# Decoder layer: gated linear attention, two convolution branches, gated feed-forward, layer embedding

A Trainium2 kernel in Tile, and a series of changes to it. Each change is traced through the code, then its result is given.

The kernel walks a plan of matmul groups; each group streams weight chunks by DMA into `raws`, and `split_w` splits every chunk into F32R high and low parts on the scalar and vector engines. `products` accumulates three matmuls per tile in `acc` PSUM banks, and each group's `evac` drains them, mostly into rotating SBUF tiles of the tags `t8` (13 slots) and `t4` (5 slots). The attention and convolution work is written as Python generators, which `advance` steps between chunks according to a credit count and `finish` completes before a group that needs them. Semaphores come from the tracked reads and writes of each tile, slots pass on when the last reader of a tile is done, and `tc.issue_after` queues task instructions behind a recent weight split.

## The inputs

The reference program's inputs, by name, type and shape:

~~~text
x: float32 [1, 256, 2048]
p: float32 [1, 1, 256, 256]
g_mix: float32 [1, 2048]
w_in: float32 [1, 2048, 17424]
sc_conv_w: float32 [1, 3, 1024]
sc_conv_b: float32 [1, 1024]
w_sc_out: float32 [1, 1024, 2048]
cf_conv_w: float32 [1, 31, 1024]
cf_conv_b: float32 [1, 1024]
cf_ln_g: float32 [1, 1024]
cf_ln_b: float32 [1, 1024]
w_cf_out: float32 [1, 1024, 2048]
w_gla_gk: float32 [1, 16, 1024]
b_gla_gk: float32 [1, 1024]
g_gla_norm: float32 [1, 512]
w_gla_out: float32 [1, 2048, 2048]
w_o: float32 [1, 2048, 2048]
g_ffn: float32 [1, 2048]
w_gate_up: float32 [1, 2048, 11264]
w_down: float32 [1, 5632, 2048]
g_ple: float32 [1, 2048]
w_ple_gate: float32 [1, 2048, 2048]
w_ple: float32 [1, 256, 2048]
g_final: float32 [2048]
~~~

## The kernel

This version passes the check below.

~~~python
from contextlib import ExitStack
import numpy as np
import concourse.bass as bass
import concourse.tile as tile
from concourse import mybir
from concourse._compat import with_exitstack
from concourse.masks import make_identity
F32 = mybir.dt.float32
F32R = mybir.dt.float32r
I32 = mybir.dt.int32
U8 = mybir.dt.uint8
AF = mybir.ActivationFunctionType
ALU = mybir.AluOpType
AX = mybir.AxisListType
PSUM = bass.MemoryType.PSUM
P = 128
T = 256
D = 2048
NB = 512
EPS = 1e-6
LEVELS = (1, 2, 4, 8, 16, 32, 64)
NL = len(LEVELS)
PREF_DMA = 2
PREF_SPLIT = 2
LAG = 2
SHARE = 0.82
CAP = 2.0
VECS = (
    ("g_mix", 16), ("g_ffn", 16), ("g_ple", 16), ("sc_conv_w", 24), ("sc_conv_b", 8),
    ("cf_conv_w", 248), ("cf_conv_b", 8), ("cf_ln_g", 8), ("cf_ln_b", 8), ("b_gla_gk", 8),
)
NV = sum(n for _, n in VECS)
class Group:
    def __init__(self, w, kts, c0, n, stat, evac, need=(), pre=None, kind="tok", cost=1.3):
        self.w, self.kts, self.c0, self.n = w, list(kts), c0, n
        self.stat, self.evac, self.need, self.pre, self.kind = stat, evac, need, pre, kind
        self.cost = cost
        self.ps = None
        self.held = []
class Chunk:
    def __init__(self, g, ks, first, last):
        self.g, self.ks, self.first, self.last = g, ks, first, last
        self.raw = None
        self.parts = None
@with_exitstack
def kernel_body(
    ctx: ExitStack,
    tc: tile.TileContext,
    x, w_in, w_sc_out, w_cf_out, w_gla_gk, g_gla_norm, w_gla_out, w_o, w_gate_up, w_down,
    w_ple_gate, w_ple, g_final, x_feat, p_feat, vecs, masks, out,
):
    nc = tc.nc
    act, dve, pe = nc.scalar, nc.vector, nc.tensor
    const = ctx.enter_context(tc.tile_pool(name="const", bufs=1))
    raws = ctx.enter_context(tc.tile_pool(name="raws", bufs=5))
    wparts = ctx.enter_context(tc.tile_pool(name="wparts", bufs=5))
    t8 = ctx.enter_context(tc.tile_pool(name="t8", bufs=13))
    t4 = ctx.enter_context(tc.tile_pool(name="t4", bufs=5))
    small = ctx.enter_context(tc.tile_pool(name="small", bufs=2))
    acc = ctx.enter_context(tc.tile_pool(name="acc", bufs=4, space=PSUM))
    misc = ctx.enter_context(tc.tile_pool(name="misc", bufs=4, space=PSUM))
    uid = [0]
    def nm(s):
        uid[0] += 1
        return f"{s}_{uid[0]}"
    def big(name, shape=(P, 8, T), dt=F32):
        return t8.tile(list(shape), dt, tag="t8", name=nm(name))
    def med(name, shape=(P, 2, NB), dt=F32):
        return t4.tile(list(shape), dt, tag="t4", name=nm(name))
    def bank(name, shape=(P, NB)):
        return misc.tile(list(shape), F32, tag="misc", name=nm(name))
    def sm(name, n, tag):
        return small.tile([P, n], F32, tag=tag, name=nm(name))
    def tt(o, a, b, op):
        dve.tensor_tensor(out=o, in0=a, in1=b, op=op)
    def stt(o, a, s, b, op0, op1):
        dve.scalar_tensor_tensor(out=o, in0=a, scalar=s, in1=b, op0=op0, op1=op1)
    def ts(o, a, s1, s2, op0, op1):
        dve.tensor_scalar(out=o, in0=a, scalar1=s1, scalar2=s2, op0=op0, op1=op1)
    def split(hi, lo, src):
        a = act.activation(out=hi, in_=src, func=AF.Copy)
        b = dve.tensor_tensor(out=lo, in0=src, in1=hi.bitcast(F32), op=ALU.subtract)
        return a.ins, b.ins
    vec = const.tile([P, NV], F32, name="vec")
    nc.sync.dma_start(out=vec[:, :16], in_=vecs[:, :16])
    xs = [med(f"x{c}", (P, 4, T)) for c in range(4)]
    vcol = {}
    col0 = 0
    for name, n in VECS:
        vcol[name] = col0
        col0 += n
    def v1(name, k):
        c = vcol[name] + k
        return vec[:, c : c + 1]
    warm = const.tile([P, 1], F32, name="warm")
    dve.memset(warm, 0.0)
    act.activation(out=warm, in_=warm, func=AF.Copy)
    ident = const.tile([P, P], F32, name="ident")
    make_identity(nc, ident)
    flip = const.tile([P, P], F32, name="flip")
    mean_d = const.tile([P, P], F32, name="mean_d")
    nc.gpsimd.memset(mean_d, 1.0 / D)
    mean_c = const.tile([P, P], F32, name="mean_c")
    nc.gpsimd.memset(mean_c, 1.0 / 1024.0)
    ones = const.tile([P, P], F32, name="ones")
    nc.gpsimd.memset(ones, 1.0)
    gnb = const.tile([P, NB], F32, name="gnb")
    lmask = const.tile([P, 2 * NL + 1, P], U8, name="lmask")
    cmask = const.tile([P, T], F32, name="cmask")
    sT = const.tile([P, 2, 4, P], F32, name="sT")
    s10 = const.tile([P, 4, P], F32, name="s10")
    junk = const.tile([P, NB], F32, name="junk")
    siga0 = const.tile([P, 2, 248], F32, name="siga0")
    featT = {}
    chunks = []
    state = {"dma": 0, "split": 0}
    def issue(c):
        g = c.g
        c.raw = []
        for k in c.ks[::2]:
            r = raws.tile([P, 2, g.n], F32, tag="raw", name=nm("raw"))
            if c is chunks[0]:
                for q in range(2):
                    nc.sync.dma_start(out=xs[0][:, k + q, :], in_=x_feat[:, k + q, :])
                    nc.sync.dma_start(out=r[:, q, :], in_=g.w[:, k + q, g.c0 : g.c0 + g.n])
            else:
                nc.sync.dma_start(out=r, in_=g.w[:, k : k + 2, g.c0 : g.c0 + g.n])
            c.raw.append(r)
        if c in chunks[:3]:
            z = chunks.index(c) + 1
            if z == 2:
                nc.sync.dma_start(out=vec[:, 16:], in_=vecs[:, 16:])
            nc.sync.dma_start(out=xs[z], in_=x_feat[:, 4 * z : 4 * z + 4, :])
    def split_w(c):
        c.parts = []
        if c.g.kind == "hold":
            b = big("whold", (P, 2, 4, c.g.n), F32R)
        for a, r in enumerate(c.raw):
            if c.g.kind == "hold":
                hi, lo = (b[:, q, 2 * a : 2 * a + 2, :] for q in range(2))
            else:
                hi = wparts.tile([P, 2, c.g.n], F32R, tag="whi", name=nm("whi"))
                lo = wparts.tile([P, 2, c.g.n], F32R, tag="wlo", name=nm("wlo"))
            if c is chunks[0]:
                for q in range(2):
                    c.g.pre([2 * a + q])
                    split(hi[:, q, :], lo[:, q, :], r[:, q, :])
            else:
                c.ins = split(hi, lo, r)
            c.parts.append((hi, lo))
    deferred = []
    tasks = []
    done = set()
    def defer(i, fn):
        deferred.append((i + LAG, fn))
    credit = [0.0]
    def advance(c):
        tiles = len(c.ks) * c.g.n / NB
        left = SHARE * 1.3 * tiles - 0.57 * tiles - (c.g.cost if c.last else 0.0)
        credit[0] = min(credit[0] + left, CAP)
        after = chunks[state["split"] - 1].ins
        with tc.issue_after(after[0]), tc.issue_after(after[1]):
            while tasks and credit[0] > 0:
                try:
                    credit[0] -= next(tasks[0][1])
                except StopIteration:
                    done.add(tasks.pop(0)[0])
    def add_task(name, gen, front=False):
        tasks.insert(0 if front else len(tasks), (name, gen))
    def finish(name):
        while name not in done:
            for q, (n, gen) in enumerate(tasks):
                if n == name:
                    for _ in gen:
                        pass
                    tasks.pop(q)
                    done.add(name)
                    break
            else:
                raise RuntimeError(name)
    def products(g, c, halves):
        for q, k in enumerate(c.ks):
            shi, slo = g.stat(k)
            whi, wlo = c.parts[q // 2]
            whi, wlo = whi[:, q % 2, :], wlo[:, q % 2, :]
            st = c.first and q == 0
            sp = c.last and q == len(c.ks) - 1
            if g.kind == "feat":
                for m in range(4):
                    o = g.ps[m // 2][:, (m % 2) * T : (m % 2 + 1) * T]
                    ms = slice(m * P, m * P + P)
                    pe.matmul(o, lhsT=whi[:, ms], rhs=shi, start=st and m % 2 == 0, stop=False)
                    pe.matmul(o, lhsT=whi[:, ms], rhs=slo, start=False, stop=False)
                    pe.matmul(o, lhsT=wlo[:, ms], rhs=shi, start=False, stop=sp and m % 2 == 1)
                continue
            for h in halves:
                o = g.ps[h][:, : g.n]
                hs = slice(h * P, h * P + P)
                pe.matmul(o, lhsT=shi[:, hs], rhs=whi, start=st, stop=False)
                pe.matmul(o, lhsT=shi[:, hs], rhs=wlo, start=False, stop=False)
                pe.matmul(o, lhsT=slo[:, hs], rhs=whi, start=False, stop=sp)
    now = [0]
    def run(plan):
        for g in plan:
            for a in range(0, len(g.kts), 4):
                chunks.append(Chunk(g, g.kts[a : a + 4], a == 0, a + 4 >= len(g.kts)))
        while now[0] < len(chunks):
            i = now[0]
            c = chunks[i]
            while state["dma"] < min(len(chunks), i + PREF_DMA + 1):
                issue(chunks[state["dma"]])
                state["dma"] += 1
            while state["split"] < min(len(chunks), i + PREF_SPLIT):
                split_w(chunks[state["split"]])
                state["split"] += 1
            for d in [d for d in deferred if d[0] <= i]:
                deferred.remove(d)
                d[1]()
            g = c.g
            if c.first:
                for name in g.need:
                    finish(name)
                g.ps = [
                    acc.tile([P, NB], F32, tag="acc", name=nm("acc")) for _ in range(2)
                ]
            if g.pre is not None and i > 0:
                g.pre(c.ks)
            if g.kind == "hold":
                products(g, c, (0,))
                g.held.append(c)
                if c.last:
                    g.evac(g, 0)
                    for z in g.held:
                        products(g, z, (1,))
                    g.evac(g, 1)
            else:
                products(g, c, (0, 1))
                if c.last:
                    g.evac(g, i)
            now[0] += 1
            advance(c)
    def newton(y, s, v):
        tt(s, y, y, ALU.mult)
        tt(s, s, v, ALU.mult)
        ts(s, s, -0.5, 1.5, ALU.mult, ALU.add)
        tt(y, y, s, ALU.mult)
    def rsqrt(ss, n, scale, tag):
        v = sm("v", n, tag + "v")
        ts(v, ss, scale, EPS, ALU.mult, ALU.add)
        s = sm("s", n, tag + "s")
        act.activation(out=s, in_=v, func=AF.Sqrt)
        y = sm("y", n, tag + "y")
        dve.reciprocal(out=y, in_=s)
        newton(y, s, v)
        return y
    def transpose_block(src, sink):
        for j in (0, 2):
            b = bank("tr", (P, 2, T))
            for q in range(2):
                for h in range(2):
                    pe.transpose(
                        b[:, q, h * P : h * P + P],
                        src[:, h, (j + q) * P : (j + q) * P + P],
                        ident,
                    )
            sink(j, b)
    def scaled_split(hi, lo, src, s):
        act.activation(out=hi, in_=src, func=AF.Copy, scale=s)
        stt(lo, src, s, hi.bitcast(F32), ALU.mult, ALU.subtract)
    def to_stat(src, hi, lo, gname=None, k0=0):
        def sink(j, b):
            if gname is None:
                split(hi[:, j : j + 2, :], lo[:, j : j + 2, :], b)
                return
            for q in range(2):
                scaled_split(hi[:, j + q, :], lo[:, j + q, :], b[:, q, :], v1(gname, k0 + j + q))
        transpose_block(src, sink)
    def col(tiles, c):
        return tiles[c // 2][:, :, (c % 2) * NB : (c % 2 + 1) * NB]
    wv = lambda w: w[0].rearrange("(k p) n -> p k n", p=P)
    w_in_v, w_gu_v, w_dn_v = wv(w_in), wv(w_gate_up), wv(w_down)
    w_sc_v, w_cf_v, w_gla_v = wv(w_sc_out), wv(w_cf_out), wv(w_gla_out)
    w_o_v, w_pg_v, w_pl_v = wv(w_o), wv(w_ple_gate), wv(w_ple)
    x_v = x[0].rearrange("(h p) d -> p h d", p=P)
    o_v = out[0].rearrange("(h p) d -> p h d", p=P)
    hT = [(big("hhi", dt=F32R), big("hlo", dt=F32R)) for _ in range(2)]
    def h_stat(k):
        return hT[k // 8][0][:, k % 8, :], hT[k // 8][1][:, k % 8, :]
    ssx = med("ssx", (P, 4, T))
    def h_pre(ks):
        c = ks[0] // 4
        for k in ks:
            hi, lo = h_stat(k)
            scaled_split(hi, lo, xs[c][:, k % 4, :], v1("g_mix", k))
    def x_squares(c):
        act.activation(out=xs[c], in_=xs[c], func=AF.Square)
        dve.tensor_reduce(out=ssx[:, c, :], in_=xs[c].rearrange("p k t -> p t k"), axis=AX.X, op=ALU.add)
    rx1 = const.tile([P, T], F32, name="rx")
    rx = rx1.unsqueeze(1).to_broadcast([P, 2, T])
    rtok = const.tile([P, 2], F32, name="rtok")
    def x_sum():
        rw = med("rw", (P, 3, T))
        dve.tensor_reduce(out=rw[:, 0, :], in_=ssx.rearrange("p c t -> p t c"), axis=AX.X, op=ALU.add)
        return rw
    def x_norm(rw):
        ss = rw[:, 0, :]
        b = bank("ms", (P, 2, T))
        pe.matmul(b[:, 0, :], lhsT=mean_d, rhs=ss, start=True, stop=True)
        for h in range(2):
            pe.matmul(b[:, 1, h * P : h * P + P], lhsT=ss[:, h * P : h * P + P], rhs=mean_d, start=True, stop=True)
        y, s, v = rx1, rw[:, 1, :], rw[:, 2, :]
        for o, a, st, vt in (
            (y, b[:, 0, :], s, v),
            (rtok, b[:, 1, :].rearrange("p (h c) -> p h c", h=2)[:, :, 0], sm("rs", 2, "rs"), sm("rv", 2, "rv")),
        ):
            dve.tensor_scalar_add(vt, a, EPS)
            act.activation(out=st, in_=vt, func=AF.Sqrt)
            dve.reciprocal(out=o, in_=st)
            newton(o, st, vt)
    def rs(h):
        return rtok[:, h : h + 1]
    def load_consts():
        nc.sync.dma_start(out=gnb, in_=g_gla_norm[0].partition_broadcast(P))
        for a in range(0, 2 * NL + 1, 8):
            n = min(8, 2 * NL + 1 - a)
            lm = med("lm", (P, 8, P), I32)
            nc.sync.dma_start(out=lm[:, :n, :], in_=masks[:, a : a + n, :])
            dve.tensor_copy(lmask[:, a : a + n, :], lm[:, :n, :])
        nc.gpsimd.memset(cmask, 1.0)
        nc.gpsimd.memset(cmask.rearrange("p (c t) -> p c t", t=64)[:, :, 0:1], 0.0)
        nc.gpsimd.memset(sT, 0.0)
        dve.tensor_copy(flip, ident[:, ::-1])
    def ev_k0(g, i):
        rw = x_sum()
        def later():
            x_norm(rw)
            load_consts()
            ev_feat("k", 0)(g, i)
        defer(i - LAG + 1, later)
    def ev_feat(key, c, scale=None):
        def f(g, i):
            if c == 0:
                featT[key] = big(key + "T")
            for m in range(2):
                o = featT[key][:, 4 * c + 2 * m : 4 * c + 2 * m + 2, :]
                b = g.ps[m].rearrange("p (q t) -> p q t", q=2)
                if scale is None:
                    tt(o, b, rx, ALU.mult)
                else:
                    stt(o, b, scale, rx, ALU.mult, ALU.mult)
            if key == "q" and c == 1:
                add_task("lev", gla_levels())
        return f
    def ev_first(g, i):
        gl = med("gl", (P, 2, 96))
        nc.gpsimd.memset(gl, 0.0)
        for h in range(2):
            for q in range(3):
                act.activation(out=gl[:, h, 32 * q : 32 * q + 16], in_=g.ps[h][:, 0:16], func=AF.Copy, scale=rs(h))
            act.activation(out=siga0[:, h, :], in_=g.ps[h][:, 16:264], func=AF.Sigmoid, scale=rs(h))
        featT["gl"] = gl
    def gla_levels():
        wraw = med("wgk", (96, 1024))
        nc.gpsimd.memset(wraw, 0.0)
        for q in range(3):
            nc.gpsimd.dma_start(out=wraw[32 * q : 32 * q + 16, :], in_=w_gla_gk[0])
        gl = featT["gl"]
        b = bank("glt")
        for h in range(2):
            pe.transpose(b[:96, h * P : h * P + P], gl[:, h, :], ident)
        gT = med("gT", (96, T), F32R)
        act.activation(out=gT, in_=b[:96, :T], func=AF.Copy)
        tt(gT[64:96, :], b[64:96, :T], gT[64:96, :].bitcast(F32), ALU.subtract)
        yield 2.0
        w3 = med("w3", (96, 1024), F32R)
        act.activation(out=w3, in_=wraw, func=AF.Copy)
        tt(w3[32:64, :], wraw[32:64, :], w3[32:64, :].bitcast(F32), ALU.subtract)
        yield 1.2
        y = big("gy")
        kT, qT = featT["k"], featT["q"]
        for e in range(4):
            b = bank("gk", (P, 2, T))
            for q in range(2):
                dt = 2 * e + q
                pe.matmul(b[:, q, :], lhsT=w3[:, dt * P : dt * P + P], rhs=gT, start=True, stop=True)
                act.activation(out=y[:, dt, :], in_=b[:, q, :], func=AF.Identity, bias=v1("b_gla_gk", dt))
            yield 0.8
        mn, na = big("gm"), big("gn")
        dve.tensor_scalar_min(mn, y, 0.0)
        stt(na, mn, 2.0, y, ALU.mult, ALU.subtract)
        yield 3.3
        for e in range(2):
            z = na[:, 4 * e : 4 * e + 4, :]
            act.activation(out=z, in_=z, func=AF.Exp)
            act.activation(out=z, in_=z, func=AF.Ln, bias=1.0)
            yield 2.0
        tt(mn, mn, na, ALU.subtract)
        yield 2.2
        bb = y
        for dt in range(8):
            dve.tensor_tensor_scan(
                out=bb[:, dt, :], data0=cmask, data1=mn[:, dt, :], initial=0.0, op0=ALU.mult, op1=ALU.add
            )
            if dt % 3 == 2:
                yield 1.6
        pr, pq = big("pr"), med("pq", (P, 4, T))
        tt(pr, kT, qT, ALU.mult)
        yield 2.2
        prv = pr.rearrange("p (e q) t -> p e q t", q=2)
        tt(pq, prv[:, :, 0, :], prv[:, :, 1, :], ALU.add)
        yield 1.1
        for h in range(2):
            b = bank("dg", (P, 4, P))
            pe.matmul(b, lhsT=ones, rhs=pq[:, :, h * P : h * P + P], start=True, stop=True)
            put(h, 2 * NL, b if h == 0 else b[:, :, ::-1])
            yield 0.6
        nat = lambda z: z[:, :, 0:P]
        rev = lambda z: z[:, :, T - 1 : P - 1 : -1]
        for l, w in enumerate(LEVELS):
            f = lambda z: z.rearrange("p t (n two w) -> p t n two w", two=2, w=w)
            f4 = lambda z: z.rearrange("p t (n two w) -> p (t n) two w", two=2, w=w)
            X = big("X")
            Xv, bv = f4(X), f4(bb)
            n = Xv.shape[1]
            ref = bv[:, :, 0, w - 1 : w].to_broadcast([P, n, w])
            if w < 64:
                tt(Xv[:, :, 1, :], bv[:, :, 1, :], ref, ALU.subtract)
                tt(Xv[:, :, 0, :], ref, bv[:, :, 0, :], ALU.subtract)
                act.activation(out=X, in_=X, func=AF.Exp, scale=0.0625)
            else:
                tt(Xv[:, :, 0, :], ref, bv[:, :, 0, :], ALU.subtract)
                act.activation(out=Xv[:, :, 0, :], in_=Xv[:, :, 0, :], func=AF.Exp, scale=0.0625)
                act.activation(out=Xv[:, :, 1, :], in_=bv[:, :, 1, :], func=AF.Exp, scale=0.0625)
            yield 2.3
            K, Q = med("XK", (P, 8, P)), med("XQ", (P, 8, P))
            Kv, Qv = f(K), f(Q)
            Xn, Xr, kn, kr, qn, qr = (f(z) for z in (nat(X), rev(X), nat(kT), rev(kT), nat(qT), rev(qT)))
            for t in range(2):
                s = slice(4 * t, 4 * t + 4)
                for o, a, k, two in (
                    (Kv, Xn, kn, 0), (Kv, Xr, kr, 1), (Qv, Xn, qn, 1), (Qv, Xr, qr, 0),
                ):
                    tt(o[:, s, :, two, :], a[:, s, :, two, :], k[:, s, :, two, :], ALU.mult)
                yield 1.2
            b = bank("sc", (P, 4, P))
            for e in range(4):
                for q in range(2):
                    dt = 2 * e + q
                    pe.matmul(b[:, e, :], lhsT=K[:, dt, :], rhs=Q[:, dt, :], start=q == 0, stop=q == 1)
            for h in range(2):
                put(h, 2 * l + h, b)
            yield 1.2
        b = bank("fl", (P, 4, P))
        pe.matmul(b, lhsT=flip, rhs=sT[:, 1, :, :], start=True, stop=True)
        dve.tensor_copy(sT[:, 1, :, :], b[:, :, ::-1])
        yield 0.6
        X = big("X")
        Xc, bc = (z.rearrange("p t (c w) -> p t c w", w=64) for z in (X, bb))
        last = lambda c: bc[:, :, c, 63:64].to_broadcast([P, 8, 64])
        tt(Xc[:, :, 1, :], last(1), bc[:, :, 1, :], ALU.subtract)
        tt(Xc[:, :, 0, :], last(0), bc[:, :, 0, :], ALU.subtract)
        tt(Xc[:, :, 0, :], Xc[:, :, 0, :], last(1), ALU.add)
        tt(Xc[:, :, 3, :], bc[:, :, 3, :], last(2), ALU.add)
        act.activation(out=Xc[:, :, 2, :], in_=bc[:, :, 2, :], func=AF.Exp, scale=0.0625)
        for c in (0, 1, 3):
            act.activation(out=Xc[:, :, c, :], in_=Xc[:, :, c, :], func=AF.Exp, scale=0.0625)
        yield 2.5
        tt(X[:, :, P:T], X[:, :, P:T], qT[:, :, P:T], ALU.mult)
        tt(X[:, :, 0:P], X[:, :, 0:P], kT[:, :, 0:P], ALU.mult)
        yield 2.3
        b = bank("sc", (P, 4, P))
        for e in range(4):
            for q in range(2):
                pe.matmul(b[:, e, :], lhsT=X[:, 2 * e + q, 0:P], rhs=X[:, 2 * e + q, P:T], start=q == 0, stop=q == 1)
        dve.tensor_copy(s10, b)
        yield 0.6
    def put(h, m, b):
        dve.copy_predicated(
            out=sT[:, h, :, :], mask=lmask[:, m, :].unsqueeze(1).to_broadcast([P, 4, P]), data=b
        )
    vt, G = [], []
    def ev_v(c):
        def f(g, i):
            if c % 2 == 0:
                vt.append(big("v", (P, 2, 1024)))
            for h in range(2):
                act.activation(out=col(vt, c)[:, h, :], in_=g.ps[h], func=AF.Copy, scale=rs(h))
        return f
    def ev_g(c):
        def f(g, i):
            if c % 2 == 0:
                G.append(big("G", (P, 2, 1024)))
            for h in range(2):
                o = col(G, c)[:, h, :]
                act.activation(out=o, in_=g.ps[h], func=AF.Sigmoid, scale=rs(h))
                stt(o, g.ps[h], rs(h), o, ALU.mult, ALU.mult)
            def later():
                o = col(G, c)
                tt(o, o, gnb.unsqueeze(1).to_broadcast([P, 2, NB]), ALU.mult)
                if c == 3:
                    add_task("att", gla_out())
            defer(i, later)
        return f
    oT = []
    def gla_out():
        for e in range(4):
            if e % 2 == 0:
                sso = sm("sso", 4, "sso")
            v, m = col(vt, e), col(G, e)
            for h in range(2):
                b = bank("ov")
                if h == 1:
                    pe.matmul(b, lhsT=s10[:, e, :], rhs=v[:, 0, :], start=True, stop=False)
                pe.matmul(b, lhsT=sT[:, h, e, :], rhs=v[:, h, :], start=h == 0, stop=True)
                q = 2 * (e % 2) + h
                act.activation(out=junk, in_=b, func=AF.Square, accum_out=sso[:, q : q + 1])
                tt(m[:, h, :], b, m[:, h, :], ALU.mult)
                yield 0.7
            if e % 2 == 0:
                continue
            ro = rsqrt(sso, 4, 1.0 / NB, "ro")
            yield 0.6
            hi, lo = big("ohi", dt=F32R), big("olo", dt=F32R)
            oT.append((hi, lo))
            for z in (e - 1, e):
                m = col(G, z)
                for h in range(2):
                    q = 2 * (z % 2) + h
                    dve.tensor_scalar_mul(m[:, h, :], m[:, h, :], ro[:, q : q + 1])
                yield 0.7
                a = (z % 2) * 4
                to_stat(m, hi[:, a : a + 4, :], lo[:, a : a + 4, :])
                yield 1.2
    sg = {}
    def ev_cfg(c):
        def f(g, i):
            m = med("sg", (P, 4, T))
            for b in range(2):
                o = m[:, 2 * b : 2 * b + 2, :]
                tt(o, g.ps[b].rearrange("p (q t) -> p q t", q=2), rx, ALU.mult)
                act.activation(out=o, in_=o, func=AF.Sigmoid)
                tt(o, o, rx, ALU.mult)
            sg["g", c] = m
        return f
    def ev_times(key, src, c):
        def f(g, i):
            if c == 0:
                featT[key] = big(key + "T")
            for b in range(2):
                tt(
                    featT[key][:, 4 * c + 2 * b : 4 * c + 2 * b + 2, :],
                    g.ps[b].rearrange("p (q t) -> p q t", q=2),
                    sg[src, c][:, 2 * b : 2 * b + 2, :],
                    ALU.mult,
                )
            if key == "u" and c == 1:
                add_task("conv", cf_conv())
        return f
    def ev_scx(c):
        def f(g, i):
            m = med("sx", (P, 4, T))
            for b in range(2):
                o = m[:, 2 * b : 2 * b + 2, :]
                tt(o, g.ps[b].rearrange("p (q t) -> p q t", q=2), rx, ALU.mult)
                tt(o, o, rx, ALU.mult)
            sg["x", c] = m
        return f
    def ev_scb(c):
        def f(g, i):
            ev_feat("b", c)(g, i)
            if c == 1:
                add_task("scc", sc_conv(), front=True)
        return f
    cfT, scT = {}, {}
    def cf_conv():
        cv = big("cv")
        uT = featT["u"]
        for f in range(8):
            for d in range(31):
                w = v1("cf_conv_w", (30 - d) * 8 + f)
                if d == 0:
                    ts(cv[:, f, :], uT[:, f, :], w, v1("cf_conv_b", f), ALU.mult, ALU.add)
                else:
                    o = cv[:, f, d:T]
                    stt(o, uT[:, f, 0 : T - d], w, o, ALU.mult, ALU.add)
                yield 0.33
        def bcast(z):
            return z.unsqueeze(1).to_broadcast([P, 8, T])
        rw = med("rw", (P, 4, T))
        ss, s, vv, rr = (rw[:, q, :] for q in range(4))
        def mean(src, name):
            dve.tensor_reduce(out=ss, in_=src.rearrange("p f t -> p t f"), axis=AX.X, op=ALU.add)
            b = bank(name)
            pe.matmul(b[:, :T], lhsT=mean_c, rhs=ss, start=True, stop=True)
            return b[:, :T]
        mu = mean(cv, "mu")
        yield 2.2
        tt(cv, cv, bcast(mu), ALU.subtract)
        sq = big("sq")
        act.activation(out=sq, in_=cv, func=AF.Square)
        yield 2.2
        var = mean(sq, "var")
        yield 2.2
        dve.tensor_scalar_add(vv, var, EPS)
        act.activation(out=s, in_=vv, func=AF.Sqrt)
        yield 0.4
        dve.reciprocal(out=rr, in_=s)
        newton(rr, s, vv)
        yield 2.2
        tt(cv, cv, bcast(rr), ALU.mult)
        yield 2.2
        s2 = big("ls")
        for f in range(8):
            g, b = v1("cf_ln_g", f), v1("cf_ln_b", f)
            act.activation(out=s2[:, f, :], in_=cv[:, f, :], func=AF.Sigmoid, scale=g, bias=b)
            act.activation(out=cv[:, f, :], in_=cv[:, f, :], func=AF.Identity, scale=g, bias=b)
            yield 0.9
        tt(cv, cv, s2, ALU.mult)
        yield 2.2
        cfT["hi"], cfT["lo"] = big("cfhi", dt=F32R), big("cflo", dt=F32R)
        split(cfT["hi"], cfT["lo"], cv)
        yield 2.2
    def sc_conv():
        tT, bT = featT["t"], featT["b"]
        scT["hi"], scT["lo"] = big("schi", dt=F32R), big("sclo", dt=F32R)
        for f in range(8):
            w = [v1("sc_conv_w", 8 * t + f) for t in range(3)]
            o = sm("sco", T, "sco")
            ts(o, tT[:, f, :], w[2], v1("sc_conv_b", f), ALU.mult, ALU.add)
            for d in (1, 2):
                stt(o[:, d:T], tT[:, f, 0 : T - d], w[2 - d], o[:, d:T], ALU.mult, ALU.add)
            tt(bT[:, f, :], o, bT[:, f, :], ALU.mult)
            yield 1.3
            if f % 4 == 3:
                s = slice(f - 3, f + 1)
                split(scT["hi"][:, s, :], scT["lo"][:, s, :], bT[:, s, :])
                yield 1.1
    sig, mg = {}, {}
    mT = [None] * 4
    def ev_m(kind, c):
        def f(g, i):
            s = med("sg" + kind)
            for h in range(2):
                if kind == "a" and c == 0:
                    act.activation(out=s[:, h, 248:512], in_=g.ps[h][:, :264], func=AF.Sigmoid, scale=rs(h))
                    act.activation(out=s[:, h, 0:248], in_=siga0[:, h, :], func=AF.Copy)
                else:
                    act.activation(out=s[:, h, :], in_=g.ps[h], func=AF.Sigmoid, scale=rs(h))
            sig[kind, c] = s
        return f
    def ev_u(kind, c):
        def f(g, i):
            s = sig[kind, c]
            if kind == "c":
                if c % 2 == 0:
                    mg[c // 2] = big("mg", (P, 2, 1024))
                for h in range(2):
                    tt(col(mg, c)[:, h, :], g.ps[h], s[:, h, :], ALU.mult)
                return
            o = col(mg, c)
            for h in range(2):
                tt(s[:, h, :], g.ps[h], s[:, h, :], ALU.mult)
            if kind == "a":
                tt(o, o, s, ALU.add)
                return
            tt(s, o, s, ALU.add)
            def later():
                m = big("mT", (P, 2, 4, T), F32R)
                mT[c] = (m[:, 0, :, :], m[:, 1, :, :])
                to_stat(s, *mT[c])
            defer(i, later)
        return f
    half = lambda d: lambda k: (d["hi"][:, k, :], d["lo"][:, k, :])
    o_stat = lambda k: (oT[k // 8][0][:, k % 8, :], oT[k // 8][1][:, k % 8, :])
    blk = lambda lst: lambda k: (lst[k // 4][0][:, k % 4, :], lst[k // 4][1][:, k % 4, :])
    ks16, ks8 = range(16), range(8)
    def Z(name, c, ev, n=NB, pre=None, kind="tok", off=0, cost=1.3):
        return Group(w_in_v, ks16, OFF[name] + c * NB + off, n, h_stat, ev, (), pre, kind, cost)
    OFF = dict(scb=0, scc=1024, scx=2048, cfa=3072, cfg=4096, q=5120, k=6144, v=7168, g=9216,
               gk=11264, ma=11280, mb=13328, mc=15376)
    def x_pre(ks):
        h_pre(ks)
        if ks[0] > 3:
            x_squares(ks[0] // 4 - 1)
        if ks[-1] == 15:
            x_squares(3)
    plan = [
        Z("k", 0, ev_k0, pre=x_pre, kind="feat"),
        Z("gk", 0, ev_first, 264),
        Z("k", 1, ev_feat("k", 1), kind="feat"),
        Z("q", 0, ev_feat("q", 0, 0.0625), kind="feat"),
        Z("q", 1, ev_feat("q", 1, 0.0625), kind="feat"),
    ]
    plan += [Z("v", c, ev_v(c), cost=0.0) for c in range(4)]
    plan += [Z("g", c, ev_g(c), cost=2.4) for c in range(4)]
    for c in range(2):
        plan.append(Z("cfg", c, ev_cfg(c), kind="feat", cost=2.4))
        plan.append(Z("cfa", c, ev_times("u", "g", c), kind="feat"))
    for c in range(2):
        plan.append(Z("scx", c, ev_scx(c), kind="feat", cost=2.4))
        plan.append(Z("scc", c, ev_times("t", "x", c), kind="feat"))
        plan.append(Z("scb", c, ev_scb(c), kind="feat"))
    for kind, w, ks, stat, need in (
        ("c", w_gla_v, ks16, o_stat, ("lev", "att")),
        ("a", w_sc_v, ks8, half(scT), ("scc",)),
        ("b", w_cf_v, ks8, half(cfT), ("conv",)),
    ):
        for c in range(4):
            if kind == "a" and c == 0:
                plan.append(Z("ma", 0, ev_m("a", 0), 264, off=248, cost=0.0))
            else:
                plan.append(Z("m" + kind, c, ev_m(kind, c), cost=0.0))
            plan.append(Group(w, ks, c * NB, NB, stat, ev_u(kind, c), need, cost=dict(c=1.3, a=2.5, b=3.7)[kind]))
    run(plan)
    rn, ssq = {}, {}
    def square_sums(key, q, src):
        if key not in ssq:
            ssq[key] = sm("ssq", 8, "ssq")
        a = ssq[key][:, q : q + 1]
        n = src.shape[-1]
        act.activation(out=junk[:, :n], in_=src, func=AF.Square, accum_out=a)
    def stats_add(key, c, src):
        for h in range(2):
            square_sums(key, 2 * c + h, src[:, h, :])
        if c == 3:
            ss = sm("ss", 2, "ss")
            dve.tensor_reduce(out=ss, in_=ssq[key][:, 0:8].rearrange("p (c h) -> p h c", h=2), axis=AX.X, op=ALU.add)
            rn[key] = rsqrt(ss, 2, 1.0 / D, "rn")
    xr2 = [big(f"xr{c}", (P, 2, 1024)) for c in range(2)]
    xr = [col(xr2, c) for c in range(4)]
    xT = {"f": [], "p": []}
    def next_stat(key, c, gname):
        if c % 2 == 0:
            xT[key].append((big("xhi", dt=F32R), big("xlo", dt=F32R)))
        hi, lo = xT[key][-1]
        a = (c % 2) * 4
        to_stat(xr[c], hi[:, a : a + 4, :], lo[:, a : a + 4, :], gname, 4 * c)
    def x_stat(key):
        return lambda k: (xT[key][k // 8][0][:, k % 8, :], xT[key][k // 8][1][:, k % 8, :])
    def ev_wo(c):
        def f(g, i):
            for h in range(2):
                tt(xr[c][:, h, :], xr[c][:, h, :], g.ps[h], ALU.add)
            stats_add("f", c, xr[c])
            defer(i, lambda: next_stat("f", c, "g_ffn"))
        return f
    for c in range(4):
        nc.gpsimd.dma_start(out=xr[c], in_=x_v[:, :, c * NB : (c + 1) * NB])
    gfb = big("gfb", (P, D))
    nc.gpsimd.dma_start(out=gfb, in_=g_final.partition_broadcast(P))
    plan = [Group(w_o_v, ks16, c * NB, NB, blk(mT), ev_wo(c)) for c in range(4)]
    aT, gt = {}, {}
    def rr(key, h):
        return rn[key][:, h : h + 1]
    def ev_gate(j):
        def f(g, i):
            m = med("ga")
            for h in range(2):
                act.activation(out=m[:, h, :], in_=g.ps[h], func=AF.Sigmoid, scale=rr("f", h))
                stt(m[:, h, :], g.ps[h], rr("f", h), m[:, h, :], ALU.mult, ALU.mult)
            gt[j] = m
        return f
    def ev_up(j):
        def f(g, i):
            m = gt[j]
            for h in range(2):
                stt(m[:, h, :], g.ps[h], rr("f", h), m[:, h, :], ALU.mult, ALU.mult)
            def later():
                a = big("aT", (P, 2, 4, T), F32R)
                aT[j] = (a[:, 0, :, :], a[:, 1, :, :])
                to_stat(m, *aT[j])
            defer(i, later)
        return f
    def ev_down(c, final):
        def f(g, i):
            for h in range(2):
                tt(xr[c][:, h, :], xr[c][:, h, :], g.ps[h], ALU.add)
            if final:
                stats_add("p", c, xr[c])
                defer(i, lambda: next_stat("p", c, "g_ple"))
        return f
    NJ = 11
    CUT = 5
    for lo, hi in ((0, CUT), (CUT, NJ)):
        for j in range(lo, hi):
            plan.append(Group(w_gu_v, ks16, j * NB, NB, x_stat("f"), ev_gate(j)))
            plan.append(Group(w_gu_v, ks16, NJ * NB + j * NB, NB, x_stat("f"), ev_up(j)))
        for c in range(4):
            plan.append(Group(w_dn_v, range(4 * lo, 4 * hi), c * NB, NB, blk(aT), ev_down(c, hi == NJ)))
    pT, pl = {}, {}
    def prep_p():
        pt = med("pt", (P, 2, T))
        nc.gpsimd.dma_start(out=pt, in_=p_feat)
        m = med("pT", (P, 2, 2, T), F32R)
        pT["hi"], pT["lo"] = m[:, 0, :, :], m[:, 1, :, :]
        split(pT["hi"], pT["lo"], pt)
    def ev_ple(c):
        def f(g, i):
            m = med("ple")
            for h in range(2):
                act.activation(out=m[:, h, :], in_=g.ps[h], func=AF.Copy)
            pl[c] = m
        return f
    def pg_half(ps, c, h, a, n, slot):
        s = med("pgs", (P, NB))[:, :n]
        act.activation(out=s, in_=ps[:, :n], func=AF.Sigmoid, scale=rr("p", h))
        xh = xr[c][:, h, a : a + n]
        z = pl[c][:, h, a : a + n]
        tt(z, s, z, ALU.mult)
        tt(xh, xh, z, ALU.add)
        square_sums("o", slot, xh)
        tt(xh, xh, gfb[:, c * NB + a : c * NB + a + n], ALU.mult)
    def ev_pg(c, a, n, slot):
        def f(g, i):
            for h in range(2):
                pg_half(g.ps[h], c, h, a, n, slot + h)
            if slot == 6:
                ss = sm("sb", 2, "sb")
                dve.tensor_reduce(out=ss, in_=ssq["o"][:, 0:8].rearrange("p (c h) -> p h c", h=2), axis=AX.X, op=ALU.add)
                rn["base"] = sm("base", 2, "base")
                ts(rn["base"], ss, 1.0 / D, EPS, ALU.mult, ALU.add)
        return f
    def ev_last(g, h):
        n, a = 256, 256
        s = med("pgs", (P, NB))[:, :n]
        act.activation(out=s, in_=g.ps[h][:, :n], func=AF.Sigmoid, scale=rr("p", h))
        act.activation(out=sm("pre", 1, "pre"), in_=s[:, 0:1], func=AF.Sqrt)
        xh, z = xr[3][:, h, a : a + n], pl[3][:, h, a : a + n]
        ss, v, q, y, u = (sm("f" + k, 1, "f" + k) for k in "svqyu")
        tt(z, s, z, ALU.mult)
        tt(xh, xh, z, ALU.add)
        dve.scalar_tensor_tensor(out=junk[:, :n], in0=xh, scalar=1.0, in1=xh, op0=ALU.mult, op1=ALU.mult, accum_out=ss)
        ts(v, ss, 1.0 / D, rn["base"][:, h : h + 1], ALU.mult, ALU.add)
        act.activation(out=q, in_=v, func=AF.Sqrt)
        if h == 0:
            act.activation(out=sm("pre", 1, "pre"), in_=q, func=AF.Sigmoid)
        tt(xh, xh, gfb[:, D - n :], ALU.mult)
        dve.reciprocal(out=y, in_=q)
        stt(u, y, v, y, ALU.mult, ALU.mult)
        ts(u, u, -0.5, 1.5, ALU.mult, ALU.add)
        for c in range(4):
            o = xr[c][:, h, :]
            if c == 1:
                r = sm("fr", 1, "fr")
                tt(r, y, u, ALU.mult)
            if c == 2:
                act.activation(out=o, in_=o, func=AF.Copy, scale=r)
            else:
                ts(o, o, y, u, ALU.mult, ALU.mult)
            nc.sync.dma_start(out=o_v[:, h, c * NB : (c + 1) * NB], in_=o)
    add_p = lambda ks: prep_p() if not pT else None
    for c in range(4):
        plan.append(Group(w_pl_v, range(2), c * NB, NB, half(pT), ev_ple(c), (), add_p))
        if c < 3:
            plan.append(Group(w_pg_v, ks16, c * NB, NB, x_stat("p"), ev_pg(c, 0, NB, 2 * c)))
    plan.append(Group(w_pg_v, ks16, 3 * NB, 256, x_stat("p"), ev_pg(3, 0, 256, 6)))
    plan.append(Group(w_pg_v, ks16, 3 * NB + 256, 256, x_stat("p"), ev_last, kind="hold"))
    run(plan)
_INS = [
    'x', 'w_in', 'w_sc_out', 'w_cf_out', 'w_gla_gk', 'g_gla_norm', 'w_gla_out', 'w_o',
    'w_gate_up', 'w_down', 'w_ple_gate', 'w_ple', 'g_final',
]
_OUTS = [((1, 256, 2048), 'float32')]
def _level_masks():
    j = np.arange(P)[:, None, None]
    w = np.array(LEVELS)[None, :, None]
    i = np.arange(P)[None, None, :]
    m = ((i // w) % 2 == 1) & (j // w == i // w - 1)
    both = np.stack([m, m[::-1, :, ::-1]], axis=2).reshape(P, 2 * NL, P)
    return np.concatenate([both, np.eye(P, dtype=bool)[:, None, :]], axis=1).astype(np.int32)
def _by_features(a):
    return np.ascontiguousarray(a.T.reshape(-1, P, a.shape[0]).transpose(1, 0, 2))
def kernel(**inputs):
    import numpy as _np
    import concourse.bacc as _bacc
    import concourse.tile as _tile
    from concourse import mybir as _mybir
    from concourse.bass_utils import run_bass_kernel_spmd as _run
    nc = _bacc.Bacc("TRN2", target_bir_lowering=False, num_devices=1)
    arrays, args = {}, []
    given = {name: _np.ascontiguousarray(inputs[name]) for name in _INS}
    given["x_feat"] = _by_features(_np.asarray(inputs["x"])[0])
    given["p_feat"] = _by_features(_np.asarray(inputs["p"])[0, 0])
    given["vecs"] = _np.ascontiguousarray(
        _np.concatenate([_np.asarray(inputs[name])[0].reshape(n, P) for name, n in VECS], axis=0).T
    )
    given["masks"] = _level_masks()
    for name, a in given.items():
        arrays[f"in_{name}_dram"] = a
        args.append(nc.dram_tensor(f"in_{name}_dram", a.shape, _mybir.dt.from_np(a.dtype), kind="ExternalInput").ap())
    for i, (shape, dtype) in enumerate(_OUTS):
        dt = _mybir.dt.from_np(_np.dtype(dtype))
        args.append(nc.dram_tensor(f"out_{i}_dram", shape, dt, kind="ExternalOutput").ap())
    with _tile.TileContext(nc) as tc:
        kernel_body(tc, *args)
    r = _run(nc, [arrays], core_ids=[0])
    got = tuple(r.results[0][f"out_{i}_dram"] for i in range(len(_OUTS)))
    return got[0]
~~~

## The check

Each version is built for the chip and then run in the instruction-level simulator with its race detector on. The run must end, and the outputs must be finite and agree with the reference within bounds. A version can fail by a data race (a PSUM bank conflict among them), a semaphore race, a deadlock, NaN or inf, wrong values, a read of memory that it has not written, or a refusal by the build. The simulator fills memory that was never written with NaN and refuses most reads of bytes that still belong to an earlier tile. Tile gives a tile its slot at its first write; tiles of one tag take their slots in the order in which the code first writes them, while other ready work may be reordered; a deadlock over slots is found when the kernel is built.

## Change 1, to the kernel above

~~~diff
--- before.py
+++ after.py
@@ -24,7 +24,7 @@
 PREF_SPLIT = 2
 LAG = 2
 SHARE = 0.82
-CAP = 2.0
+CAP = 3.0
 VECS = (
     ("g_mix", 16), ("g_ffn", 16), ("g_ple", 16), ("sc_conv_w", 24), ("sc_conv_b", 8),
     ("cf_conv_w", 248), ("cf_conv_b", 8), ("cf_ln_g", 8), ("cf_ln_b", 8), ("b_gla_gk", 8),
@@ -336,7 +336,7 @@
             x_norm(rw)
             load_consts()
             ev_feat("k", 0)(g, i)
-        defer(i - LAG + 1, later)
+        defer(i, later)
     def ev_feat(key, c, scale=None):
         def f(g, i):
             if c == 0:
@@ -403,15 +403,18 @@
             )
             if dt % 3 == 2:
                 yield 1.6
-        pr, pq = big("pr"), med("pq", (P, 4, T))
+        pr, pq = big("pr"), [med("pq", (P, 4, T), z) for z in (F32, F32R, F32R)]
         tt(pr, kT, qT, ALU.mult)
         yield 2.2
         prv = pr.rearrange("p (e q) t -> p e q t", q=2)
-        tt(pq, prv[:, :, 0, :], prv[:, :, 1, :], ALU.add)
+        tt(pq[0], prv[:, :, 0, :], prv[:, :, 1, :], ALU.add)
+        yield 1.1
+        split(pq[1], pq[2], pq[0])
         yield 1.1
         for h in range(2):
             b = bank("dg", (P, 4, P))
-            pe.matmul(b, lhsT=ones, rhs=pq[:, :, h * P : h * P + P], start=True, stop=True)
+            for z in range(2):
+                pe.matmul(b, lhsT=ones, rhs=pq[1 + z][:, :, h * P : h * P + P], start=z == 0, stop=z == 1)
             put(h, 2 * NL, b if h == 0 else b[:, :, ::-1])
             yield 0.6
         nat = lambda z: z[:, :, 0:P]
@@ -502,16 +505,33 @@
             defer(i, later)
         return f
     oT = []
+    def three(o, a, b, start, stop):
+        pe.matmul(o, lhsT=a[0], rhs=b[0], start=start, stop=False)
+        pe.matmul(o, lhsT=a[0], rhs=b[1], start=False, stop=False)
+        pe.matmul(o, lhsT=a[1], rhs=b[0], start=False, stop=stop)
     def gla_out():
+        sp = [med("sp", (P, 2, 4, P), F32R) for _ in range(2)]
+        s1 = med("sp", (P, 2, 4, P), F32R)
+        for h in range(2):
+            split(sp[0][:, h, :, :], sp[1][:, h, :, :], sT[:, h, :, :])
+            yield 0.6
+        split(s1[:, 0, :, :], s1[:, 1, :, :], s10)
+        yield 0.6
         for e in range(4):
             if e % 2 == 0:
                 sso = sm("sso", 4, "sso")
-            v, m = col(vt, e), col(G, e)
+                vv = [big("vp", (P, 2, 1024), F32R) for _ in range(2)]
+                for h in range(2):
+                    split(vv[0][:, h, :], vv[1][:, h, :], vt[e // 2][:, h, :])
+                    yield 1.2
+            m = col(G, e)
+            cs = slice((e % 2) * NB, (e % 2 + 1) * NB)
+            v = [[z[:, h, cs] for z in vv] for h in range(2)]
             for h in range(2):
                 b = bank("ov")
                 if h == 1:
-                    pe.matmul(b, lhsT=s10[:, e, :], rhs=v[:, 0, :], start=True, stop=False)
-                pe.matmul(b, lhsT=sT[:, h, e, :], rhs=v[:, h, :], start=h == 0, stop=True)
+                    three(b, [s1[:, q, e, :] for q in range(2)], v[0], True, False)
+                three(b, [z[:, h, e, :] for z in sp], v[h], h == 0, True)
                 q = 2 * (e % 2) + h
                 act.activation(out=junk, in_=b, func=AF.Square, accum_out=sso[:, q : q + 1])
                 tt(m[:, h, :], b, m[:, h, :], ALU.mult)
@@ -686,8 +706,8 @@
             x_squares(3)
     plan = [
         Z("k", 0, ev_k0, pre=x_pre, kind="feat"),
+        Z("k", 1, ev_feat("k", 1), kind="feat"),
         Z("gk", 0, ev_first, 264),
-        Z("k", 1, ev_feat("k", 1), kind="feat"),
         Z("q", 0, ev_feat("q", 0, 0.0625), kind="feat"),
         Z("q", 1, ev_feat("q", 1, 0.0625), kind="feat"),
     ]
~~~

This change splits the `pq`, `sT`, `s10` and `vt` matmul operands of the attention tasks into F32R high and low parts, raises `CAP`, defers the first `k` evacuation further and moves `k` 1 ahead of `gk`. Two things are to be checked: whether `ones` and `pq[1 + z]` have dtypes that one matmul accepts together, and whether the `t4` and `t8` slots suffice for the added `sp` and `vp` tiles.

`ones` is still declared `const.tile([P, P], F32, name="ones")` and filled by `nc.gpsimd.memset(ones, 1.0)`. The diff makes `pq` a list of three tiles with dtypes F32, F32R and F32R, and the matmul now reads `lhsT=ones, rhs=pq[1 + z][...]`. For `z` = 0 that pairs an F32 stationary operand with the F32R tile `pq[1]`; `z` = 1 pairs it with `pq[2]`, also F32R. A matmul with a float32 or float32r input needs both inputs in that one dtype. The kernel's other matmuls keep to this: `w3` and `gT` are both F32R, `mean_d` and `ss` both F32. The `dg` matmul does not, and it is rejected as it is traced.

The `sp` and `vp` tiles are first written in `gla_out`, task `"att"`, which stands behind `"lev"` in `tasks`. The three `sp` tiles take three of the five `t4` slots, and a `vp` pair takes two of thirteen in `t8`. The build reaches the `z` = 0 matmul in `gla_levels` before any of them, and stops there.

Verdict: the build refuses it.

Result: the version was refused by the build.

~~~text
AssertionError: matmul: lhsT has dtype dt.float32 and rhs dt.float32r; when either input is float32 or float32r both must have the same dtype (the compiler back end fails NEFF generation with NCC_IBIR034 "Mixing of 32-bit and non-32-bit Matmult inputs not supported"); tensor_copy one operand into a tile of the other's dtype
  line 734, in kernel_body: run(plan)
  line 241, in run: advance(c)
  line 165, in advance: credit[0] -= next(tasks[0][1])
  line 417, in gla_levels: pe.matmul(b, lhsT=ones, rhs=pq[1 + z][:, :, h * P : h * P + P], start=z == 0, stop=z == 1)
~~~

## Change 2, to the kernel above

This one passes the check and is taken as given; a later change starts from it.

~~~diff
--- before.py
+++ after.py
@@ -24,7 +24,7 @@
 PREF_SPLIT = 2
 LAG = 2
 SHARE = 0.82
-CAP = 2.0
+CAP = 3.0
 VECS = (
     ("g_mix", 16), ("g_ffn", 16), ("g_ple", 16), ("sc_conv_w", 24), ("sc_conv_b", 8),
     ("cf_conv_w", 248), ("cf_conv_b", 8), ("cf_ln_g", 8), ("cf_ln_b", 8), ("b_gla_gk", 8),
@@ -57,8 +57,8 @@
     t8 = ctx.enter_context(tc.tile_pool(name="t8", bufs=13))
     t4 = ctx.enter_context(tc.tile_pool(name="t4", bufs=5))
     small = ctx.enter_context(tc.tile_pool(name="small", bufs=2))
-    acc = ctx.enter_context(tc.tile_pool(name="acc", bufs=4, space=PSUM))
-    misc = ctx.enter_context(tc.tile_pool(name="misc", bufs=4, space=PSUM))
+    acc = ctx.enter_context(tc.tile_pool(name="acc", bufs=5, space=PSUM))
+    misc = ctx.enter_context(tc.tile_pool(name="misc", bufs=3, space=PSUM))
     uid = [0]
     def nm(s):
         uid[0] += 1
@@ -102,8 +102,8 @@
     nc.gpsimd.memset(mean_d, 1.0 / D)
     mean_c = const.tile([P, P], F32, name="mean_c")
     nc.gpsimd.memset(mean_c, 1.0 / 1024.0)
-    ones = const.tile([P, P], F32, name="ones")
-    nc.gpsimd.memset(ones, 1.0)
+    ones = const.tile([P, P], F32R, name="ones")
+    dve.tensor_scalar(out=ones, in0=mean_d, scalar1=float(D), scalar2=None, op0=ALU.mult)
     gnb = const.tile([P, NB], F32, name="gnb")
     lmask = const.tile([P, 2 * NL + 1, P], U8, name="lmask")
     cmask = const.tile([P, T], F32, name="cmask")
@@ -336,7 +336,7 @@
             x_norm(rw)
             load_consts()
             ev_feat("k", 0)(g, i)
-        defer(i - LAG + 1, later)
+        defer(i, later)
     def ev_feat(key, c, scale=None):
         def f(g, i):
             if c == 0:
@@ -403,15 +403,18 @@
             )
             if dt % 3 == 2:
                 yield 1.6
-        pr, pq = big("pr"), med("pq", (P, 4, T))
+        pr, pq = big("pr"), [med("pq", (P, 4, T), z) for z in (F32, F32R, F32R)]
         tt(pr, kT, qT, ALU.mult)
         yield 2.2
         prv = pr.rearrange("p (e q) t -> p e q t", q=2)
-        tt(pq, prv[:, :, 0, :], prv[:, :, 1, :], ALU.add)
+        tt(pq[0], prv[:, :, 0, :], prv[:, :, 1, :], ALU.add)
+        yield 1.1
+        split(pq[1], pq[2], pq[0])
         yield 1.1
         for h in range(2):
             b = bank("dg", (P, 4, P))
-            pe.matmul(b, lhsT=ones, rhs=pq[:, :, h * P : h * P + P], start=True, stop=True)
+            for z in range(2):
+                pe.matmul(b, lhsT=ones, rhs=pq[1 + z][:, :, h * P : h * P + P], start=z == 0, stop=z == 1)
             put(h, 2 * NL, b if h == 0 else b[:, :, ::-1])
             yield 0.6
         nat = lambda z: z[:, :, 0:P]
@@ -502,16 +505,33 @@
             defer(i, later)
         return f
     oT = []
+    def three(o, a, b, start, stop):
+        pe.matmul(o, lhsT=a[0], rhs=b[0], start=start, stop=False)
+        pe.matmul(o, lhsT=a[0], rhs=b[1], start=False, stop=False)
+        pe.matmul(o, lhsT=a[1], rhs=b[0], start=False, stop=stop)
     def gla_out():
+        sp = [med("sp", (P, 2, 4, P), F32R) for _ in range(2)]
+        s1 = med("sp", (P, 2, 4, P), F32R)
+        for h in range(2):
+            split(sp[0][:, h, :, :], sp[1][:, h, :, :], sT[:, h, :, :])
+            yield 0.6
+        split(s1[:, 0, :, :], s1[:, 1, :, :], s10)
+        yield 0.6
         for e in range(4):
             if e % 2 == 0:
                 sso = sm("sso", 4, "sso")
-            v, m = col(vt, e), col(G, e)
+                vv = [big("vp", (P, 2, 1024), F32R) for _ in range(2)]
+                for h in range(2):
+                    split(vv[0][:, h, :], vv[1][:, h, :], vt[e // 2][:, h, :])
+                    yield 1.2
+            m = col(G, e)
+            cs = slice((e % 2) * NB, (e % 2 + 1) * NB)
+            v = [[z[:, h, cs] for z in vv] for h in range(2)]
             for h in range(2):
                 b = bank("ov")
                 if h == 1:
-                    pe.matmul(b, lhsT=s10[:, e, :], rhs=v[:, 0, :], start=True, stop=False)
-                pe.matmul(b, lhsT=sT[:, h, e, :], rhs=v[:, h, :], start=h == 0, stop=True)
+                    three(b, [s1[:, q, e, :] for q in range(2)], v[0], True, False)
+                three(b, [z[:, h, e, :] for z in sp], v[h], h == 0, True)
                 q = 2 * (e % 2) + h
                 act.activation(out=junk, in_=b, func=AF.Square, accum_out=sso[:, q : q + 1])
                 tt(m[:, h, :], b, m[:, h, :], ALU.mult)
@@ -686,8 +706,8 @@
             x_squares(3)
     plan = [
         Z("k", 0, ev_k0, pre=x_pre, kind="feat"),
+        Z("k", 1, ev_feat("k", 1), kind="feat"),
         Z("gk", 0, ev_first, 264),
-        Z("k", 1, ev_feat("k", 1), kind="feat"),
         Z("q", 0, ev_feat("q", 0, 0.0625), kind="feat"),
         Z("q", 1, ev_feat("q", 1, 0.0625), kind="feat"),
     ]
~~~

## Change 3, on top of change 2

~~~diff
--- before.py
+++ after.py
@@ -298,12 +298,10 @@
     rx1 = const.tile([P, T], F32, name="rx")
     rx = rx1.unsqueeze(1).to_broadcast([P, 2, T])
     rtok = const.tile([P, 2], F32, name="rtok")
-    def x_sum():
+    def x_norm():
         rw = med("rw", (P, 3, T))
-        dve.tensor_reduce(out=rw[:, 0, :], in_=ssx.rearrange("p c t -> p t c"), axis=AX.X, op=ALU.add)
-        return rw
-    def x_norm(rw):
         ss = rw[:, 0, :]
+        dve.tensor_reduce(out=ss, in_=ssx.rearrange("p c t -> p t c"), axis=AX.X, op=ALU.add)
         b = bank("ms", (P, 2, T))
         pe.matmul(b[:, 0, :], lhsT=mean_d, rhs=ss, start=True, stop=True)
         for h in range(2):
@@ -331,12 +329,9 @@
         nc.gpsimd.memset(sT, 0.0)
         dve.tensor_copy(flip, ident[:, ::-1])
     def ev_k0(g, i):
-        rw = x_sum()
-        def later():
-            x_norm(rw)
-            load_consts()
-            ev_feat("k", 0)(g, i)
-        defer(i, later)
+        x_norm()
+        load_consts()
+        ev_feat("k", 0)(g, i)
     def ev_feat(key, c, scale=None):
         def f(g, i):
             if c == 0:
@@ -384,7 +379,7 @@
                 dt = 2 * e + q
                 pe.matmul(b[:, q, :], lhsT=w3[:, dt * P : dt * P + P], rhs=gT, start=True, stop=True)
                 act.activation(out=y[:, dt, :], in_=b[:, q, :], func=AF.Identity, bias=v1("b_gla_gk", dt))
-            yield 0.8
+        yield 0.3
         mn, na = big("gm"), big("gn")
         dve.tensor_scalar_min(mn, y, 0.0)
         stt(na, mn, 2.0, y, ALU.mult, ALU.subtract)
~~~

This change runs `x_norm`, `load_consts` and the first `k` evacuation directly in `ev_k0`, and replaces the yield after each `gk` bank with one yield after all four. Two things are to be checked: whether `rw` and the `lm` tiles get `t4` slots when first written at that earlier point, and whether four `gk` banks written without a yield can cycle through the three `misc` slots.

`xs` and `ssx` fill the five `t4` slots. `ev_k0` is called after the last chunk's `x_pre`, which has written `x_squares(2)` and `x_squares(3)`; the readers of all four `xs` tiles, `h_pre` and `x_squares`, therefore stand earlier in the code and none touches `rw`. The first write of `rw` is the `tensor_reduce` over `ssx`, which depends on every `x_squares` anyway. Four slots come free; `rw` takes one, and `load_consts` takes two `lm` tiles for its 15 masks in steps of 8. `x_norm` writes `rx1` before `ev_feat("k", 0)` reads it and `rtok` before `ev_first` reads it.

`misc` has three slots, and the order of first writes is `glt`, then four `gk` banks. The third `gk` bank takes the slot of `glt`, which is freed by the copy and the subtraction into `gT`. The fourth takes the slot of the first `gk` bank, freed by its two Identity activations into `y`, whose `t8` slot is already held. None of these readers needs a later bank. The yield is only a Python pause, so moving it leaves the order within this loop unchanged.

Verdict: it passes the check.

Result: the version passed the check.

## Change 4, to the kernel above

~~~diff
--- before.py
+++ after.py
@@ -128,8 +128,6 @@
             c.raw.append(r)
         if c in chunks[:3]:
             z = chunks.index(c) + 1
-            if z == 2:
-                nc.sync.dma_start(out=vec[:, 16:], in_=vecs[:, 16:])
             nc.sync.dma_start(out=xs[z], in_=x_feat[:, 4 * z : 4 * z + 4, :])
     def split_w(c):
         c.parts = []
@@ -146,7 +144,7 @@
                     c.g.pre([2 * a + q])
                     split(hi[:, q, :], lo[:, q, :], r[:, q, :])
             else:
-                c.ins = split(hi, lo, r)
+                split(hi, lo, r)
             c.parts.append((hi, lo))
     deferred = []
     tasks = []
@@ -158,13 +156,11 @@
         tiles = len(c.ks) * c.g.n / NB
         left = SHARE * 1.3 * tiles - 0.57 * tiles - (c.g.cost if c.last else 0.0)
         credit[0] = min(credit[0] + left, CAP)
-        after = chunks[state["split"] - 1].ins
-        with tc.issue_after(after[0]), tc.issue_after(after[1]):
-            while tasks and credit[0] > 0:
-                try:
-                    credit[0] -= next(tasks[0][1])
-                except StopIteration:
-                    done.add(tasks.pop(0)[0])
+        while tasks and credit[0] > 0:
+            try:
+                credit[0] -= next(tasks[0][1])
+            except StopIteration:
+                done.add(tasks.pop(0)[0])
     def add_task(name, gen, front=False):
         tasks.insert(0 if front else len(tasks), (name, gen))
     def finish(name):
~~~

This change removes the DMA into `vec[:, 16:]` from `issue`, the recording of `c.ins` in `split_w`, and the `tc.issue_after` blocks around the task loop in `advance`. Two things are to be checked: whether every column of `vec` that `v1` hands to an instruction has been written, and whether task instructions without those ordering edges still obtain and free their slots without a deadlock.

`vec` has `NV` = 360 columns. The only remaining write is `nc.sync.dma_start(out=vec[:, :16], in_=vecs[:, :16])`, which covers `g_mix`, columns 0 to 15. `h_pre` stays inside that range. The counts in `VECS` before `b_gla_gk` add up to 16 + 16 + 16 + 24 + 8 + 248 + 8 + 8 + 8 = 352, so `bias=v1("b_gla_gk", dt)` in `gla_levels` reads columns 352 to 359. Nothing writes them, so there is no producer to wait for. The convolution weights, `g_ffn` and `g_ple` lie past column 15 as well, and their readers come later in the code.

`tc.issue_after` adds ordering edges and frees no slot, and `c.ins` had no reader except `after`. Every order allowed with the edges stays allowed without them. Tiles of one tag still take slots in code order, so an instruction that runs sooner cannot take an earlier tile's slot; no deadlock arises there. The build completes, and the run meets the read of unwritten `vec` bytes. The activation would add whatever those bytes hold to the gate values.

Verdict: it reads memory that it has not written, or goes out of bounds.

Result: the version read memory that it had not written, or went out of bounds.

~~~text
RuntimeError: Attempt to read data for sbuf tensor vec_79 (id: 6) accessed memory that's uninitialized
~~~

## Change 5, to the kernel above

~~~diff
--- before.py
+++ after.py
@@ -23,7 +23,7 @@
 PREF_DMA = 2
 PREF_SPLIT = 2
 LAG = 2
-SHARE = 0.82
+SHARE = 0.8
 CAP = 2.0
 VECS = (
     ("g_mix", 16), ("g_ffn", 16), ("g_ple", 16), ("sc_conv_w", 24), ("sc_conv_b", 8),
@@ -42,6 +42,12 @@
         self.g, self.ks, self.first, self.last = g, ks, first, last
         self.raw = None
         self.parts = None
+class InOrder:
+    def __init__(self, tc, engine):
+        self.tc, self.engine = tc, engine
+    def __getattr__(self, name):
+        f = getattr(self.engine, name)
+        return lambda *a, **k: self.tc.keep_in_program_order(f(*a, **k))
 @with_exitstack
 def kernel_body(
     ctx: ExitStack,
@@ -50,7 +56,7 @@
     w_ple_gate, w_ple, g_final, x_feat, p_feat, vecs, masks, out,
 ):
     nc = tc.nc
-    act, dve, pe = nc.scalar, nc.vector, nc.tensor
+    act, dve, pe = nc.scalar, InOrder(tc, nc.vector), nc.tensor
     const = ctx.enter_context(tc.tile_pool(name="const", bufs=1))
     raws = ctx.enter_context(tc.tile_pool(name="raws", bufs=5))
     wparts = ctx.enter_context(tc.tile_pool(name="wparts", bufs=5))
@@ -78,11 +84,10 @@
     def ts(o, a, s1, s2, op0, op1):
         dve.tensor_scalar(out=o, in0=a, scalar1=s1, scalar2=s2, op0=op0, op1=op1)
     def split(hi, lo, src):
-        a = act.activation(out=hi, in_=src, func=AF.Copy)
-        b = dve.tensor_tensor(out=lo, in0=src, in1=hi.bitcast(F32), op=ALU.subtract)
-        return a.ins, b.ins
+        act.activation(out=hi, in_=src, func=AF.Copy)
+        tt(lo, src, hi.bitcast(F32), ALU.subtract)
     vec = const.tile([P, NV], F32, name="vec")
-    nc.sync.dma_start(out=vec[:, :16], in_=vecs[:, :16])
+    nc.sync.dma_start(out=vec, in_=vecs)
     xs = [med(f"x{c}", (P, 4, T)) for c in range(4)]
     vcol = {}
     col0 = 0
@@ -128,8 +133,6 @@
             c.raw.append(r)
         if c in chunks[:3]:
             z = chunks.index(c) + 1
-            if z == 2:
-                nc.sync.dma_start(out=vec[:, 16:], in_=vecs[:, 16:])
             nc.sync.dma_start(out=xs[z], in_=x_feat[:, 4 * z : 4 * z + 4, :])
     def split_w(c):
         c.parts = []
@@ -146,7 +149,7 @@
                     c.g.pre([2 * a + q])
                     split(hi[:, q, :], lo[:, q, :], r[:, q, :])
             else:
-                c.ins = split(hi, lo, r)
+                split(hi, lo, r)
             c.parts.append((hi, lo))
     deferred = []
     tasks = []
@@ -158,21 +161,19 @@
         tiles = len(c.ks) * c.g.n / NB
         left = SHARE * 1.3 * tiles - 0.57 * tiles - (c.g.cost if c.last else 0.0)
         credit[0] = min(credit[0] + left, CAP)
-        after = chunks[state["split"] - 1].ins
-        with tc.issue_after(after[0]), tc.issue_after(after[1]):
-            while tasks and credit[0] > 0:
-                try:
-                    credit[0] -= next(tasks[0][1])
-                except StopIteration:
-                    done.add(tasks.pop(0)[0])
+        while tasks and credit[0] > 0:
+            try:
+                credit[0] -= next(tasks[0][1])
+            except StopIteration:
+                done.add(tasks.pop(0)[0])
     def add_task(name, gen, front=False):
         tasks.insert(0 if front else len(tasks), (name, gen))
     def finish(name):
         while name not in done:
             for q, (n, gen) in enumerate(tasks):
                 if n == name:
-                    for _ in gen:
-                        pass
+                    left = [z for z in gen]
+                    print("FINISH", name, sum(left))
                     tasks.pop(q)
                     done.add(name)
                     break
@@ -298,12 +299,10 @@
     rx1 = const.tile([P, T], F32, name="rx")
     rx = rx1.unsqueeze(1).to_broadcast([P, 2, T])
     rtok = const.tile([P, 2], F32, name="rtok")
-    def x_sum():
+    def x_norm():
         rw = med("rw", (P, 3, T))
-        dve.tensor_reduce(out=rw[:, 0, :], in_=ssx.rearrange("p c t -> p t c"), axis=AX.X, op=ALU.add)
-        return rw
-    def x_norm(rw):
         ss = rw[:, 0, :]
+        dve.tensor_reduce(out=ss, in_=ssx.rearrange("p c t -> p t c"), axis=AX.X, op=ALU.add)
         b = bank("ms", (P, 2, T))
         pe.matmul(b[:, 0, :], lhsT=mean_d, rhs=ss, start=True, stop=True)
         for h in range(2):
@@ -331,12 +330,9 @@
         nc.gpsimd.memset(sT, 0.0)
         dve.tensor_copy(flip, ident[:, ::-1])
     def ev_k0(g, i):
-        rw = x_sum()
-        def later():
-            x_norm(rw)
-            load_consts()
-            ev_feat("k", 0)(g, i)
-        defer(i - LAG + 1, later)
+        x_norm()
+        load_consts()
+        ev_feat("k", 0)(g, i)
     def ev_feat(key, c, scale=None):
         def f(g, i):
             if c == 0:
@@ -713,12 +709,15 @@
             plan.append(Group(w, ks, c * NB, NB, stat, ev_u(kind, c), need, cost=dict(c=1.3, a=2.5, b=3.7)[kind]))
     run(plan)
     rn, ssq = {}, {}
-    def square_sums(key, q, src):
+    def square_sums(key, q, src, on=None):
         if key not in ssq:
-            ssq[key] = sm("ssq", 8, "ssq")
+            ssq[key] = sm("ssq", 10, "ssq")
         a = ssq[key][:, q : q + 1]
         n = src.shape[-1]
-        act.activation(out=junk[:, :n], in_=src, func=AF.Square, accum_out=a)
+        if on is dve:
+            dve.scalar_tensor_tensor(out=junk[:, :n], in0=src, scalar=1.0, in1=src, op0=ALU.mult, op1=ALU.mult, accum_out=a)
+        else:
+            act.activation(out=junk[:, :n], in_=src, func=AF.Square, accum_out=a)
     def stats_add(key, c, src):
         for h in range(2):
             square_sums(key, 2 * c + h, src[:, h, :])
~~~

This change wraps `nc.vector` in `InOrder`, drops `tc.issue_after`, loads `vec` in one DMA, runs `x_norm` inside `ev_k0`, lowers `SHARE` and widens `ssq`. Two things are to be checked: whether no vector instruction kept in program order waits on a slot or value that only a later-written vector instruction releases, and whether `tc.keep_in_program_order` accepts what every wrapped `dve` call returns.

A full chunk earns 0.8·1.3·4 − 0.57·4 = 1.88 credits. From the start of `"lev"` to the evacuation of `scb` 1 this gives about 109.8. `"lev"` costs 70.9 and `"att"` 14.4, so about 74 of the 248 convolution steps are written when `front=True` puts `sc_conv` first. After its `f` = 3, `split` writes `schi` on the scalar engine and `sclo` by a wrapped `tt`. `t8` then holds `hT` 4, `oT` 4, `uT`, `tT`, `bT`, `cv` and `schi`: 13 of 13.

`tT` and `bT` are needed by the vector calls for `f` = 4 to 7, `uT` and `cv` by the remaining convolution calls, `schi` by the `sclo` write itself and by later matmuls. `hT` and `oT` are needed by matmuls on later chunks, whose `lo` is a wrapped `tt`. All these vector calls follow the `sclo` write and are kept behind it, so no slot comes free. Those held `lo` writes also keep `raw` slots, and weight DMAs stop.

Every wrapped name is an instruction builder like the one behind the old `b.ins`; the circle is in their order.

Verdict: it deadlocks.

Result: the version deadlocked.

~~~text
DeadlockException: Deadlock detected!
Tile sclo_712_5473 (needed by I-5605, InstTensorTensor from kernel.py::50) is waiting for a slot of tag 't8' of pool 't8' (bufs=13); all of that tag's slots are held by bT_631_4680, cv_597_4353, hhi_5_107, hhi_7_109, hlo_6_108, hlo_8_110, ohi_524_3765, ohi_579_4199, olo_525_3766, olo_580_4200, schi_711_5472, tT_604_4417, uT_464_3267.
Tile raw_747_5657 (needed by I-5658, InstDMACopy from kernel.py::132) is waiting for a slot of tag 'raw' of pool 'raws' (bufs=5); all of that tag's slots are held by raw_731_5568, raw_732_5570, raw_737_5606, raw_738_5608, raw_746_5655.
If the tiles on a line above must be live at the same time, raise bufs= for their tag or give some of them another tag.
  line 893, in kernel: with _tile.TileContext(nc) as tc:
~~~
